# A change to a kernel

A Trainium2 kernel in raw Bass. Each change is traced through the code before it is run; then its result is given, and at the end why.

## The inputs

From the reference program:

~~~python
D_MODEL = 1024
BATCH = 1
SEQ = 256
DEPTH = 2
DEC_BATCH = 8
DEC_SEQ = 1
PAST_LEN = 1024
PAGE_SIZE = 128
HEAD_DIM = 128
ROPE_THETA = 500000.0
EPS = 1e-6
QBLK = 128
NEG = -1e30
N_EVEN = (DEPTH + 1) // 2
N_ODD = DEPTH // 2
A_HEADS = 4
A_QK_DIM = HEAD_DIM // 2
A_WIDTH = A_HEADS * HEAD_DIM
B_HEADS = 4
B_WIDTH = B_HEADS * HEAD_DIM
IDX_HEADS = 4
IDX_DIM = 64
IDX_TOPK = 256
C_HEADS = 4
C_WIDTH = C_HEADS * HEAD_DIM
CMP_BLK = 32
CMP_STRIDE = 16
CMP_HIDDEN = 256
SEL_BLK = 64
N_SEL = 16
C_WINDOW = 512
FORCE_BONUS = 1e4
D_PAIRS = ((128, 1), (512, 4), (2048, 16))
D_HEADS = 4
D_WIDTH = D_HEADS * HEAD_DIM
EVEN_SPLITS = (A_WIDTH, A_WIDTH, A_WIDTH, A_WIDTH, B_WIDTH, HEAD_DIM, HEAD_DIM, B_WIDTH, IDX_HEADS * IDX_DIM, IDX_DIM, IDX_HEADS)
E_EVEN = sum(EVEN_SPLITS)
ODD_SPLITS = (C_WIDTH, HEAD_DIM, HEAD_DIM, HEAD_DIM, HEAD_DIM, HEAD_DIM, HEAD_DIM, 3 * C_HEADS, C_WIDTH) + (D_WIDTH,) * (3 * len(D_PAIRS)) + (D_WIDTH,)
E_ODD = sum(ODD_SPLITS)
~~~

The reference program's inputs, by name, type and shape:

~~~text
x_prompt: float32 [1, 256, 1024]
x_sample: float32 [8, 1, 1024]
cache_a_k: float32 [1, 80, 128, 4, 2, 64]
cache_a_v: float32 [1, 80, 128, 4, 128]
cache_b_k: float32 [1, 80, 128, 128]
cache_b_v: float32 [1, 80, 128, 128]
cache_b_idx: float32 [1, 80, 128, 64]
cache_c_cmp_k: float32 [1, 80, 128, 128]
cache_c_cmp_v: float32 [1, 80, 128, 128]
cache_c_sel_k: float32 [1, 80, 128, 128]
cache_c_sel_v: float32 [1, 80, 128, 128]
state_c_win_k: float32 [1, 8, 512, 128]
state_c_win_v: float32 [1, 8, 512, 128]
state_d_k0: float32 [1, 8, 128, 4, 128]
state_d_v0: float32 [1, 8, 128, 4, 128]
state_d_k1: float32 [1, 8, 512, 4, 128]
state_d_v1: float32 [1, 8, 512, 4, 128]
state_d_k2: float32 [1, 8, 1024, 4, 128]
state_d_v2: float32 [1, 8, 1024, 4, 128]
page_table: int32 [8, 8]
pre_norm: float32 [2, 1024]
post_norm: float32 [2, 1024]
w_in_even: float32 [1, 1024, 3652]
w_out_even: float32 [1, 1024, 1024]
diff_lambda: float32 [1, 4, 64]
w_in_odd: float32 [1, 1024, 6924]
w_out_odd: float32 [1, 1024, 1024]
cmp_pos: float32 [1, 2, 32, 128]
cmp_w1: float32 [1, 2, 32, 128, 256]
cmp_w2: float32 [1, 2, 256, 128]
~~~

## The kernel

This version passes the check below. Parts that the changes do not touch are left out, as marked.

~~~python
import math
from contextlib import ExitStack
import numpy as np
import concourse.bass as bass
from concourse import mybir
F32 = mybir.dt.float32
I32 = mybir.dt.int32
ALU = mybir.AluOpType
ACT = mybir.ActivationFunctionType
AX = mybir.AxisListType
D = 1024
KT = D // 128
HD = 128
H = 4
NB = 8
# ... lines 16 to 33 left out
CB, CS, CH = 32, 16, 256
NC_S, NC_P = 63, 15
NSEL = 17
WIN = 512
TOPK_P, TOPK_S = 64, 256
# ... lines 39 to 97 left out
        self.full, self.free, self.view, self.banks = full, free, view, banks
        self.made = self.read = 0
    def claim(self, k=1):
        at = self.made % self.banks
        self.made += k
        self.filling = self.view[:, at * 512:(at + k) * 512]
        return max(0, self.made - self.banks)
    def arrive(self, k=1):
        at = self.read % self.banks
        self.read += k
        self.reading = self.view[:, at * 512:(at + k) * 512]
        return self.read
def ap(view, *dims, at=0):
    return bass.AP(view.tensor, view.offset + at, [list(view.ap[0])] + [list(d) for d in dims])
def build(nc, ins, outs):
    ctx = ExitStack()
    with ctx:
# ... lines 115 to 117 left out
        def sem(name):
            if name not in sems:
                sems[name] = ctx.enter_context(nc.semaphore(name))
            return sems[name]
# ... lines 122 to 125 left out
        ring = sb("ring", [128, SLOTS * SLOT])
        Z = sb("Z", [128, 3 * E_ODD])
# ... lines 128 to 142 left out
        PT = sb("PT", [128, 768])
        BM = sb("BM", [128, 384])
# ... lines 145 to 148 left out
        posT = sb("posT", [128, 64])
        W2 = sb("W2", [128, 2, 2, HD])
        bias1 = sb("bias1", [128, 2, 2])
# ... lines 152 to 163 left out
        T = Ring(sem("T_full"), sem("T_free"), psum[:, 0:1024], 2)
        S = Ring(sem("S_full"), sem("S_free"), psum[:, 1024:2048], 2)
        P = Ring(sem("P_full"), sem("P_free"), psum[:, 2048:3072], 2)
        O = Ring(sem("O_full"), sem("O_free"), psum[:, 3072:4096], 2)
        items, place, released = [], {}, {}
        def item(name, queue, parts):
            place[name] = (len(items) % SLOTS, None)
            items.append((name, queue, parts))
# ... lines 172 to 178 left out
        def weights(kind, l, w, cs):
            for c, n in cs:
                src = w[0].rearrange("(k p) n -> p k n", p=128)[:, :, c:c + n]
                item(f"{kind}{l}_{c}", "sp", [("w", src, n)])
        def gathered(name, cache, cols, per_slot):
# ... lines 184 to 193 stand in the diff
        for i, c in enumerate(chunks(0)):
# ... lines 195 to 206 stand in the diff
        weights("wout", 0, w_out[0], [(0, 512), (512, 512)])
# ... lines 208 to 215 stand in the diff
            item(n + "_0", "sp", [("full", ins[w][0].rearrange("b (p r) d -> p b (r d)", r=4))])
        for kv in "kv":
            for g, (_, d) in enumerate(PAIRS):
                src = ins[f"state_d_{kv}{g}"][0].rearrange("b (n j) h e -> n j b (h e)", j=d)[:, 0]
                item(f"d{kv}_{g}", "sp", [("rows", src, DN[g])])
        weights("wout", 1, w_out[1], [(0, 512), (512, 512)])
        order = {n: i for i, (n, _, _) in enumerate(items)}
        arrival, arrived = {}, {}
        for i, (n, queue, parts) in enumerate(items):
            s = f"slot_{'loaded' if queue == 'sp' else 'gathered'}{i % SLOTS}"
            arrived[s] = arrived.get(s, 0) + 16 * len(parts)
            arrival[n] = (sem(s), arrived[s])
        def slot_of(name):
            s = order[name] % SLOTS
            return ring[:, s * SLOT:(s + 1) * SLOT]
        level, seen, marks, latest = {}, {}, {}, [None, 0]
        def count(s, by=1):
            level[s.name] = level.get(s.name, 0) + by
            latest[:] = [s, level[s.name]]
            return level[s.name]
        def due(who, name, k=1):
            seen[who, name] = seen.get((who, name), 0) + k
            return seen[who, name]
        def mark(name, s, value):
            marks[name] = (s, value)
        def release(name, s, value):
            released[name] = (s, value)
# ... lines 243 to 245 left out
        rowsT = Z[:, R0:R0 + 8208]
        Y = [Z[:, R0 + t * D:R0 + (t + 1) * D] for t in range(3)]
        kc_rows = Z[:, R0 + 8208:R0 + 8208 + 1024]
        hid = xT[:, :, :].rearrange("p k c -> p (k c)")[:, 0:1024]
        hid2 = xT[:, :, :].rearrange("p k c -> p (k c)")[:, 1024:2048]
        kept_keys = SM[:, :, :].rearrange("p a c -> p (a c)")[0:8, 512:1536]
        preps, units = {0: [], 1: []}, {0: [], 1: []}
# ... lines 253 to 325 left out
        def stream(eng, i, name, parts):
# ... lines 327 to 329 left out
            for part in parts:
                if part[0] == "w":
                    _, src, n = part
                    eng.dma_start(ap(slot[:, 0:1], [n, KT], [1, n]), src).then_inc(arrived, 16)
                elif part[0] == "full":
                    _, src = part
                    a, b = src.shape[1:]
                    eng.dma_start(ap(slot[:, 0:1], [b, a], [1, b]), src).then_inc(arrived, 16)
                elif part[0] == "rows":
                    _, src, n = part
# ... lines 340 to 383 left out
        for name, n in [(f"d_{kv}{g}", 512) for g in range(3) for kv in "kv"] + [("c_win_k", 128), ("c_win_v", 128)]:
            src, dst = ins["state_" + name], outs["s_" + name]
            old, new = src.shape[2], dst.shape[2]
            kept = new - 1
            for b in range(NB):
                m = kept * n // 16
                MOVES.append((bass.AP(dst.tensor, dst.offset + b * new * n, [[m, 16], [1, m]]),
                              bass.AP(src.tensor, src.offset + (b * old + old - kept) * n, [[m, 16], [1, m]])))
        block = ctx.enter_context(nc.Block())
        @block.tensor
        def _(pe):
            mm = nc.tensor.matmul
# ... lines 396 to 434 stand in the diff
                for _ in range(n):
                    if next(steps, "end") == "end":
                        break
            def second(kv, hid, step, nb, n):
# ... lines 439 to 464 left out
            def decode_rows(w, n):
                pe.wait_ge(P.free, P.claim())
                out = P.filling
                for k in range(KT):
                    g = 32 * (k % 4)
                    last = mm(out[g:g + 32, 0:n], xTs[:, k, :], w[:, k * n:(k + 1) * n], start=k < 4, stop=k >= 4)
                last.then_inc(P.full, 1)
            def decode_sum(n):
                pe.wait_ge(sem("partials"), due("pe", "partials"))
# ... lines 474 to 480 stand in the diff
                    w = slot_of(f"win{l}_{c}")
# ... lines 482 to 487 stand in the diff
                    between(i)
                decode_sum(cs[-1][1])
            def project_out(l, tile_done):
                ws = []
                for c in (0, 512):
                    pe.wait_ge(*arrival[f"wout{l}_{c}"])
# ... lines 494 to 524 left out
            def output(u, n):
# ... lines 526 to 535 left out
                pe.wait_ge(T.free, T.made)
# ... lines 537 to 545 left out
            def attention(l, us, n0, between):
                for i in range(len(us) + 1):
                    for p in preps[l]:
                        if p["at"] == FIRST_UNIT[n0] + i and i < len(us):
                            do_prep(l, p)
# ... lines 551 to 557 stand in the diff
                for j in (0, 1):
# ... lines 559 to 570 left out
                pe.wait_ge(T.free, T.made)
# ... lines 572 to 581 left out
            def dec_query(z, q, w, k, wk):
# ... lines 583 to 589 left out
                pe.wait_ge(T.free, T.made)
            def dec_own_key(w):
# ... lines 592 to 598 stand in the diff
                    pe.wait_ge(sem("dec_mask"), due("pe", "dec_mask"))
                    for half in range(2):
                        mm(out[0:32, half * 512:(half + 1) * 512], C("e32", 8),
                           SR[0:8, half * 512:(half + 1) * 512], start=True, stop=False)
                jobs = [(b, half) for b in range(NB) for half in range(tiles // 4)]
                filled = [None] * len(jobs)
                for i in range(len(jobs) + 1):
                    if i < len(jobs):
                        b, half = jobs[i]
                        pe.wait_ge(*arrival[f"{name}_{b // per_slot}"])
                        slot = slot_of(f"{name}_{b // per_slot}")
                        pe.wait_ge(T.free, T.claim())
                        tp = T.filling
                        for j in range(4):
                            c = (b % per_slot) * tiles * w + (half * 4 + j) * w
                            last = tr(tp[0:w, j * 128:(j + 1) * 128], slot[:, c:c + w])
                        last.then_inc(T.full, 1)
                        filled[i] = T.made
# ... lines 617 to 622 stand in the diff
                                  KTs[0:w, (i - 1) % 2, :], start=b == 0 and not masked, stop=b == NB - 1)
                        if i < len(jobs):
                            last.then_inc(sem("keys_used"), 1)
                last.then_inc(S.full, 2)
            def dec_probs_T(rows, tiles):
# ... lines 628 to 644 left out
            def dec_values(name, per_slot, tiles, z, v):
# ... lines 646 to 655 left out
                mm(out[0:32, 0:HD], PNT[0:8, 0, 0:32], z[0:8, v:v + HD], start=False, stop=True).then_inc(O.full, 1)
# ... lines 657 to 659 left out
            def dec_shared(z, name, per_slot, tiles, q, k, v, masked, new_query, vper):
                if new_query:
                    dec_query(z, q, HD, k, HD)
                else:
# ... lines 664 to 666 left out
                    pe.wait_ge(T.free, T.made)
                dec_own_key(HD)
                dec_scores(name + "k", per_slot, tiles, HD, masked)
# ... lines 670 to 677 stand in the diff
                        b, rq = i // 2, i % 2
                        pe.wait_ge(T.free, T.claim())
                        tp = T.filling
                        for j in range(4):
                            c = b * 1024 + (rq * 4 + j) * 128
                            last = tr(tp[:, j * 128:(j + 1) * 128], slot[:, c:c + 128])
                        last.then_inc(T.full, 1)
                    release(f"rows{kv}_{half}", T.full, T.made)
                pe.wait_ge(T.free, T.made)
            def broadcast_query(zs, q, b):
                pe.wait_ge(O.free, O.claim())
                out = O.filling
                mm(out[:, :], ap(C("one8", 8)[:, b:b + 1], [0, 128]), zs[0:8, q:q + 512],
                   start=True, stop=True).then_inc(O.full, 1)
# ... lines 692 to 698 left out
            for l in (0, 1):
                z, zs = zt[l], zt[l][2]
                if l == 0:
                    def between(i):
                        if i == 2:
                            pe.wait_ge(sem("own_a"), due("pe", "own_a"))
                            pe.wait_ge(O.free, O.claim())
# ... lines 706 to 714 stand in the diff
                    pe.wait_ge(O.free, O.claim())
# ... lines 716 to 725 stand in the diff
                    for half in range(2):
                        last = mm(out[0:8, half * 512:(half + 1) * 512], small[0:32, 16:24],
# ... lines 728 to 730 left out
                    out = O.filling
# ... lines 732 to 746 stand in the diff
                        tp = T.filling
                        for j in range(4):
# ... lines 749 to 763 stand in the diff
                    pe.wait_ge(sem("pd_pairs"), due("pe", "pd_pairs"))
                    pe.wait_ge(O.free, O.claim())
                    out = O.filling
                    for b in range(NB):
                        pe.wait_ge(*arrival[f"av_{b}"])
# ... lines 769 to 773 left out
                        release(f"av_{b}", sem("av_used"), b + 1)
# ... lines 775 to 780 left out
                    mm(out[0:32, 0:1], C("e32", 8), small[0:8, 50:51], start=True, stop=True).then_inc(O.full, 1)
                    dec_shared(zs, "b", 4, 8, EVEN["qb"], EVEN["kb"], EVEN["vb"], True, True, 4)
                else:
                    def between(i):
                        if i != CMP_AT:
                            return
                        pe.wait_ge(P.free, P.made - 2)
                        pe.wait_ge(T.free, T.claim())
                        tp = T.filling
                        for j in range(4):
                            c = ODD["kcr"] if j < 2 else ODD["vcr"]
                            last = tr(tp[:, j * 128:(j + 1) * 128], z[j % 2][:, c:c + 128])
                        last.then_inc(T.full, 1)
# ... lines 794 to 801 stand in the diff
                        tp = T.filling
# ... lines 803 to 809 stand in the diff
                    for b in range(NB):
                        last = mm(out[0:32, 0:NC_S], QD[:, b, :], kcT[:, b, 0:NC_S], start=b == 0, stop=b == NB - 1)
# ... lines 812 to 846 left out
                    for g in range(3):
# ... lines 848 to 855 left out
                        if g < 2:
                            last.then_inc(sem("dv_used"), 1)
                            release(f"dv_{g}", sem("dv_used"), g + 1)
# ... lines 859 to 864 left out
                pe.wait_ge(T.free, T.made)
# ... lines 866 to 869 left out
                if l == 0:
                    to_xT(1, "xn", lambda t, k: PD[:, k * 128:(k + 1) * 128], 2)
                    pe.wait_ge(T.free, T.made)
        @block.scalar
# ... lines 874 to 891 stand in the diff
                copy(PT[:, 0:n], pp[:, 0:n]).then_inc(P.free, 1)
                eng.wait_ge(P.free, count(P.free))
# ... lines 894 to 911 stand in the diff
                    .then_inc(sem("squares"), 1)
# ... lines 913 to 916 left out
            def to_xT(t):
                n = TOK[t][1]
                for half in range(2):
# ... lines 920 to 925 left out
                    copy(dst, ap(tp[:, 0:1], [128, 4], [1, n])).then_inc(T.free, 1)
                    eng.wait_ge(T.free, count(T.free))
            def rows_out(dst, n):
                eng.wait_ge(P.full, P.arrive())
                pp = P.reading
# ... lines 931 to 943 left out
            def project(l, between):
                cs = chunks(l)
                z = zt[l]
                for i in range(len(cs) + 1):
                    if i < len(cs):
                        c, n = cs[i]
                        rows_out(z[0][:, c:c + n], n)
                    if i:
                        cp, np_ = cs[i - 1]
                        rows_out(z[2][0:8, cp:cp + np_], np_)
                        mark(("z", l, i - 1), *latest)
                    if i < len(cs):
                        rows_out(z[1][:, c:c + n], n)
                        partials(n)
                    if i:
                        for name in GATES[l].get(i - 1, ()):
                            gate(l, name)
                    if i < len(cs):
                        between(i)
# ... lines 963 to 980 left out
            def exps(u, n):
                eng.wait_ge(*marks[("s", n)])
                nk = u["nk"]
                for m in range(u["maps"]):
                    x = SM[:, n % 2, m * nk:(m + 1) * nk]
                    signal, by = (sem("exp_a" if u["kind"] == "a" else "probs"), 1) if m == u["maps"] - 1 else (sem("act_chain"), 1)
                    act(x, x, ACT.Exp, scale=-1.0, bias=stat[:, (n % 2) * 4 + m:(n % 2) * 4 + m + 1],
                        accum_out=stat[:, 64 + (n % 4) * 4 + m:65 + (n % 4) * 4 + m]).then_inc(signal, by)
                    eng.wait_ge(signal, count(signal, by))
            def probs_T(u, n):
                blocks = u["pmaps"] * u["kt"]
                for i0 in range(0, blocks, 4):
# ... lines 993 to 995 left out
                    if i0 == 0 and n:
# ... lines 997 to 1008 stand in the diff
            def dec_query(w, with_key, dense=True):
                eng.wait_ge(T.full, T.arrive())
                tp = T.reading
                copy(ap(QD[0:w, 0, 0:1], [36, NB], [1, H]), ap(tp[0:w, 0:1], [1, NB], [8, H]))\
                    .then_inc(sem("act_chain"), 1)
                eng.wait_ge(sem("act_chain"), count(sem("act_chain")))
                signal, by = (sem("act_chain"), 1) if with_key else (T.free, 1)
                copy(ap(QF[0:w, 0:1], [4, NB], [1, H]), ap(tp[0:w, 0:1], [1, NB], [8, H])).then_inc(signal, by)
                eng.wait_ge(signal, count(signal, by))
                if with_key:
                    copy(KN[0:w, :], tp[0:w, 32:40]).then_inc(T.free, 1)
                    eng.wait_ge(T.free, count(T.free))
            def dec_scores(tiles, w):
                n = NB * tiles // 4
                base = seen.get(("act", "keys_used"), 0)
                for i in range(n):
                    eng.wait_ge(T.full, T.arrive())
                    tp = T.reading
                    if i >= 2:
                        eng.wait_ge(sem("keys_used"), base + i - 1)
                    copy(KTs[0:w, i % 2, :], tp[0:w, :]).then_inc(T.free, 1)
                    eng.wait_ge(T.free, count(T.free))
                seen["act", "keys_used"] = base + n - 1
# ... lines 1032 to 1043 left out
            def dec_new(rows, n, s):
                eng.wait_ge(T.full, T.arrive())
                tp = T.reading
                copy(PNT[:, 0:n, 0:rows], ap(tp[0:8, 0:1], [rows, n], [1, rows])).then_inc(T.free, 1)
# ... lines 1048 to 1050 left out
            def dec_shared(tiles, n, new_query):
                if new_query:
                    dec_query(HD, True)
                else:
                    eng.wait_ge(T.full, T.arrive())
                    tp = T.reading
                    copy(KN[:, :], tp[:, 0:8]).then_inc(T.free, 1)
                    eng.wait_ge(T.free, count(T.free))
                dec_scores(tiles, HD)
# ... lines 1060 to 1067 stand in the diff
                        copy(ap(rowsT[:, b * 1024 + rq * 4:b * 1024 + rq * 4 + 1], [1, 4], [8, 128]),
                             ap(tp[:, 0:1], [128, 4], [1, 128])).then_inc(T.free, 1)
                        eng.wait_ge(T.free, count(T.free))
# ... lines 1071 to 1074 left out
            copy(posT[:, :], tp[:, 0:64]).then_inc(T.free, 1)
# ... lines 1076 to 1082 left out
            cache_rows(0)
            for l in (0, 1):
                z, zs = zt[l], zt[l][2]
                if l == 1:
                    eng.wait_ge(sem("out0"), 16 * len(OUTS0))
# ... lines 1088 to 1096 stand in the diff
                        w = 512 if j < 2 else 256
                        if j == 0:
# ... lines 1099 to 1109 stand in the diff
                        copy(kcT[:, half * 4:half * 4 + 4, 0:NC_S],
                             ap(tp[:, 0:1], [128, 4], [1, NC_S])).then_inc(T.free, 1)
# ... lines 1112 to 1118 stand in the diff
                    tp = T.reading
                    copy(SA[:, :], tp[:, :]).then_inc(T.free, 1)
# ... lines 1121 to 1123 left out
                else:
                    def between(i):
                        if i != CMP_AT:
                            return
                        eng.wait_ge(T.full, T.arrive())
                        tp = T.reading
                        copy(QK[:, 5, :], tp[:, :]).then_inc(T.free, 1)
# ... lines 1131 to 1137 stand in the diff
                                act(x, x, ACT.Tanh, scale=GELU_C).then_inc(signal, by)
                                eng.wait_ge(signal, count(signal, by))
                        eng.wait_ge(T.full, T.arrive())
                        tp = T.reading
                        copy(kcTp[:, 0:NC_P], tp[:, 0:NC_P]).then_inc(T.free, 1)
                        eng.wait_ge(T.free, count(T.free))
# ... lines 1144 to 1150 left out
                    copy(ap(PD[0:NC_S, 0:1], [36, NB], [1, H]), ap(tp[0:NC_S, 0:1], [4, NB], [1, H]))\
                        .then_inc(sem("act_chain"), 1)
                    eng.wait_ge(sem("act_chain"), count(sem("act_chain")))
# ... lines 1154 to 1165 left out
                    for g in range(3):
                        n = DN[g]
                        signal, by = (T.free, 1) if g == 2 else (sem("act_chain"), 1)
# ... lines 1169 to 1176 left out
                            .then_inc(sem("act_chain"), 1)
                        eng.wait_ge(sem("act_chain"), count(sem("act_chain")))
# ... lines 1179 to 1196 left out
        def _(eng):
# ... lines 1198 to 1217 left out
                eng.wait_ge(sem("hid"), due("dve", "hid"))
# ... lines 1219 to 1225 left out
                eng.sem_inc(sem("gelu_in"), 1)
                count(sem("gelu_in"))
# ... lines 1228 to 1281 left out
            def score_a(b):
                eng.wait_ge(*arrival[f"ak_{b}"])
                slot = slot_of(f"ak_{b}")
                eng.wait_ge(O.full, O.arrive())
                o = O.reading
                kv3 = ap(slot[:, 0:1], [512, ROWS], [1, 512])
                tt(kv3, kv3, ap(o[:, 0:1], [0, ROWS], [1, 512]), mul).then_inc(O.free, 1)
                eng.wait_ge(O.free, count(O.free))
                V.tensor_reduce(ap(SA[:, b * 8:b * 8 + 1], [64, ROWS], [1, 8]),
                                ap(slot[:, 0:1], [512, ROWS], [64, 8], [1, 64]), AX.X, add)\
                    .then_inc(sem("dve_chain"), 1)
                eng.wait_ge(sem("dve_chain"), count(sem("dve_chain")))
                release(f"ak_{b}", *latest)
            def soft(u, n):
# ... lines 1296 to 1300 left out
                step = 512 if u["kind"] == "a" else nk
                for m in range(u["maps"]):
                    signal, by = (S.free, u["banks"]) if m == u["maps"] - 1 else (sem("dve_chain"), 1)
# ... lines 1304 to 1359 left out
            def attention(l, us, n0, between=lambda: None):
                for i in range(len(us) + 2):
                    if i < len(us):
                        soft(us[i], n0 + i)
                        between()
                    if 1 <= i <= len(us) and us[i - 1]["kind"] == "a":
                        combine(us[i - 1], n0 + i - 1)
                    if i >= 2:
                        finish(us[i - 2], n0 + i - 2, l)
# ... lines 1369 to 1375 left out
            def fill(steps, n=1000):
                for _ in range(n):
                    if next(steps, "end") == "end":
                        break
# ... lines 1380 to 1407 left out
            def head_rows(kind, wide):
                eng.wait_ge(O.full, O.arrive())
                o = O.reading
                src = ap(o[0:32, 0:1], [128 if wide else 0, H], [1, 128])
# ... lines 1412 to 1488 left out
            for l in (0, 1):
                z, zs = zt[l], zt[l][2]
                n_chunks = len(chunks(l))
                for i in range(n_chunks):
# ... lines 1493 to 1497 left out
                    if l == 0 and i == 1:
                        tt(RT[0:8, 0:256], zs[0:8, 0:256], zs[0:8, 512:768], mul).then_inc(sem("dve_chain"), 1)
# ... lines 1500 to 1503 left out
                        tt(RT[0:8, 0:256], zs[0:8, 256:512], zs[0:8, 768:1024], mul).then_inc(sem("dve_chain"), 1)
# ... lines 1505 to 1510 left out
                        V.tensor_tensor_reduce(out=small[0:64, 0:8], in0=o[0:64, 0:8], in1=C("hm64", 64), scale=1.0,
# ... lines 1512 to 1519 stand in the diff
                        for kv in range(2):
# ... lines 1521 to 1523 left out
                            if kv == 0:
                                V.tensor_copy(BM[0:NC_P, 128:256], s[0:NC_P, 0:128]).then_inc(S.free, 2)
                                eng.wait_ge(S.free, count(S.free, 2))
                                rope(BM[0:NC_P, 128:129], 1, HD, 16, C("ropecp", NC_P))
                            else:
                                V.tensor_copy(VCp[0:NC_P, :], s[0:NC_P, 0:128]).then_inc(S.free, 2)
# ... lines 1530 to 1535 left out
                if l == 0:
# ... lines 1537 to 1541 left out
                        .then_inc(O.free, 1)
# ... lines 1543 to 1548 stand in the diff
                       0.0, None, ALU.max).then_inc(S.free, 2)
# ... lines 1550 to 1557 stand in the diff
                    s = S.reading
# ... lines 1559 to 1565 left out
                    filler = topk(work, TOPK_S, small[0:8, 52:60])
                    attention(0, units[0][0:8], 0, lambda: fill(filler, 2))
                    for t in (0, 1):
                        nk = 128 * (t + 1)
                        acc = SM[:, t, 0:nk]
                        for j in (0, 1):
                            eng.wait_ge(S.full, S.arrive())
                            s = S.reading
                            for i in (0, 1):
                                w = z[t][:, EVEN["wi"] + 2 * j + i:EVEN["wi"] + 2 * j + i + 1]
                                dst = acc if j + i == 0 else SM[:, t, 256:256 + nk]
                                signal, by = (S.free, 1) if i else (sem("dve_chain"), 1)
# ... lines 1578 to 1848 left out
def kernel(**inputs):
# ... lines 1850 to 1852 left out
    arrays, ins, outs = {}, {}, {}
# ... lines 1854 to 1856 left out
        ins[name] = nc.dram_tensor(f"in_{name}", a.shape, mybir.dt.from_np(a.dtype), kind="ExternalInput").ap()
    shapes = out_shapes()
    for name, shape in shapes:
        outs[name] = nc.dram_tensor(f"out_{name}", shape, F32, kind="ExternalOutput").ap()
# ... lines 1861 to 1863 left out
~~~

## The check

Each version is built for the chip and then run in the instruction-level simulator with its race detector on. The run must end, and the outputs must be finite and agree with the reference within bounds. A version can fail by a data race, a semaphore race, a deadlock, NaN or inf, wrong values, a read of memory that it has not written, or a refusal by the build. The simulator fills memory that was never written with NaN and refuses most reads of bytes that still belong to an earlier tile.

## Change 1, to the kernel above

~~~diff
--- before.py
+++ after.py
@@ -184,10 +184,9 @@
             for s in range(0, NB, per_slot):
                 item(f"{name}_{s // per_slot}", "pool",
                      [("gather", cache, b, (b - s) * ROWS * cols, ROWS * cols) for b in range(s, s + per_slot)])
-        def w1(tag, kv):
-            for half in range(2):
-                src = ins["cmp_w1"][0, kv, half * 16:half * 16 + 16].rearrange("r d h -> d r h")
-                item(f"{tag}{kv}_{half}", "sp", [("full", src)])
+        def w1(tag, kv, half):
+            src = ins["cmp_w1"][0, kv, half * 16:half * 16 + 16].rearrange("r d h -> d r h")
+            item(f"{tag}{kv}_{half}", "sp", [("full", src)])
         gathered("rows0", ins["cache_c_cmp_k"], HD, 4)
         def gathered_one(name, cache, b):
             item(f"{name}_{b}", "pool", [("gather", cache, b, 0, ROWS * 512)])
@@ -195,12 +194,14 @@
             weights("win", 0, w_in[0], [c])
             if i >= 2:
                 gathered_one("ak", ins["cache_a_k"], i - 2)
+        gathered_one("ak", ins["cache_a_k"], 6)
+        w1("w1s", 0, 0)
         gathered("idx", ins["cache_b_idx"], 64, 8)
-        gathered_one("ak", ins["cache_a_k"], 6)
         gathered_one("ak", ins["cache_a_k"], 7)
-        w1("w1s", 0)
+        w1("w1s", 0, 1)
         gathered("rows1", ins["cache_c_cmp_v"], HD, 4)
-        w1("w1s", 1)
+        w1("w1s", 1, 0)
+        w1("w1s", 1, 1)
         gathered("av", ins["cache_a_v"], 512, 1)
         gathered("bk", ins["cache_b_k"], HD, 4)
         gathered("bv", ins["cache_b_v"], HD, 4)
@@ -208,8 +209,9 @@
         for i, c in enumerate(chunks(1)):
             weights("win", 1, w_in[1], [c])
             if i == CMP_AT:
-                w1("w1p", 0)
-                w1("w1p", 1)
+                for kv in range(2):
+                    for half in range(2):
+                        w1("w1p", kv, half)
         gathered("ck", ins["cache_c_sel_k"], HD, 4)
         gathered("cv", ins["cache_c_sel_v"], HD, 4)
         for n, w in (("wk", "state_c_win_k"), ("wv", "state_c_win_v")):
@@ -396,39 +398,40 @@
             def tr(out, in_):
                 n = in_.shape[0]
                 return nc.tensor.transpose(out, in_, C("ident", n)[:, 0:n])
-            def folded(kv, tag, lhs, m):
-                pe.wait_ge(*arrival[f"{tag}{kv}_0"])
-                a = slot_of(f"{tag}{kv}_0")
-                pe.wait_ge(*arrival[f"{tag}{kv}_1"])
-                b = slot_of(f"{tag}{kv}_1")
-                pe.wait_ge(P.free, P.claim())
-                out = P.filling
-                for r in range(CB):
+            def folded(kv, tag, lhs, m, rs=range(CB)):
+                pe.wait_ge(T.free, T.claim())
+                out = T.filling
+                for r in rs:
+                    if r % 16 == 0:
+                        pe.wait_ge(*arrival[f"{tag}{kv}_{r // 16}"])
+                        w = slot_of(f"{tag}{kv}_{r // 16}")
                     g = 32 * (r % 4)
-                    last = mm(out[g:g + m, 0:CH], lhs(r), (a if r < 16 else b)[:, (r % 16) * CH:(r % 16 + 1) * CH],
-                              start=r < 4, stop=r >= CB - 4)
-                last.then_inc(P.full, 1)
+                    last = mm(out[g:g + m, 0:CH], lhs(r), w[:, (r % 16) * CH:(r % 16 + 1) * CH],
+                              start=r < rs[0] + 4, stop=r > rs[-1] - 4)
+                last.then_inc(T.full, 1)
                 pe.wait_ge(sem("hid_partials"), due("pe", "hid_partials"))
-                pe.wait_ge(P.free, P.claim())
-                out = P.filling
+                pe.wait_ge(T.free, T.claim())
+                out = T.filling
                 for h in range(2):
                     last = mm(out[:, h * 16:h * 16 + m], PT[:, 512 + h * 128:512 + (h + 1) * 128], C("fold")[:, 0:m],
                               start=True, stop=True)
-                last.then_inc(P.full, 1)
+                last.then_inc(T.full, 1)
             def compress(kv):
-                pe.wait_ge(*arrival[f"w1s{kv}_0"])
-                a = slot_of(f"w1s{kv}_0")
-                pe.wait_ge(*arrival[f"w1s{kv}_1"])
-                b = slot_of(f"w1s{kv}_1")
-                for h in range(2):
-                    pe.wait_ge(P.free, P.claim())
-                    hp = P.filling
-                    for r in range(CB):
-                        w = (a if r < 16 else b)[:, (r % 16) * CH + h * 128:(r % 16) * CH + h * 128 + 128]
-                        last = mm(hp[:, 0:512], w, ap(rowsT[:, r:r + 1], [CS, 512]), start=r == 0, stop=r == CB - 1)
-                        if r == CB - 1:
-                            last.then_inc(P.full, 1)
-                            release(f"w1s{kv}_0", P.full, P.made)
+                pe.wait_ge(P.free, P.claim(2))
+                out = P.filling
+                for r in range(CB):
+                    if r % 16 == 0:
+                        pe.wait_ge(*arrival[f"w1s{kv}_{r // 16}"])
+                        w = slot_of(f"w1s{kv}_{r // 16}")
+                    for h in range(2):
+                        last = mm(out[:, h * 512:(h + 1) * 512],
+                                  w[:, (r % 16) * CH + h * 128:(r % 16) * CH + h * 128 + 128],
+                                  ap(rowsT[:, r:r + 1], [CS, 512]), start=r == 0, stop=r == CB - 1)
+                        if r == 15 and h == 1:
+                            last.then_inc(sem("w1_used"), 1)
+                            release(f"w1s{kv}_0", sem("w1_used"), kv + 1)
+                        if r == CB - 1 and h == 1:
+                            last.then_inc(P.full, 2)
                             release(f"w1s{kv}_1", P.full, P.made)
                         yield
             def fill(steps, n=1000):
@@ -474,7 +477,7 @@
                 pe.wait_ge(P.free, P.claim())
                 out = P.filling
                 mm(out[0:8, 0:n], C("fold")[:, 0:8], PT[:, 0:n], start=True, stop=True).then_inc(P.full, 1)
-            def project(l, between):
+            def project(l, between, halfway=lambda i: None):
                 cs = chunks(l)
                 for i, (c, n) in enumerate(cs):
                     pe.wait_ge(*arrival[f"win{l}_{c}"])
@@ -482,6 +485,7 @@
                     prompt_rows(0, w, n)
                     if i:
                         decode_sum(cs[i - 1][1])
+                        halfway(i)
                     prompt_rows(1, w, n)
                     decode_rows(w, n)
                     release(f"win{l}_{c}", P.full, P.made)
@@ -551,7 +555,7 @@
                     if i < len(us):
                         scores(us[i], n0 + i)
                     if i:
-                        between()
+                        between(i)
                         output(us[i - 1], n0 + i - 1)
             def index_prompt():
                 z = zt[0]
@@ -592,7 +596,7 @@
                 pe.wait_ge(O.free, O.claim())
                 out = O.filling
                 mm(out[0:32, 0:8], QF[0:w, :], KN[0:w, :], start=True, stop=True).then_inc(O.full, 1)
-            def dec_scores(name, per_slot, tiles, w, masked):
+            def dec_scores(name, per_slot, tiles, w, masked, between=lambda: None):
                 pe.wait_ge(S.free, S.claim(2))
                 out = S.filling
                 if masked:
@@ -617,6 +621,7 @@
                         if b % per_slot == per_slot - 1 and half == tiles // 4 - 1:
                             release(f"{name}_{b // per_slot}", T.full, T.made)
                     if i:
+                        between()
                         b, half = jobs[i - 1]
                         pe.wait_ge(T.free, filled[i - 1])
                         last = mm(out[0:32, half * 512:(half + 1) * 512], QD[0:w, b, :],
@@ -670,8 +675,8 @@
                 dec_probs_T(32, [(r * 128, 128) for r in range(tiles)])
                 dec_new_T(32, 1)
                 dec_values(name + "v", vper, tiles, z, v)
-            def cache_rows(kv):
-                for half in range(2):
+            def cache_rows(kv, halves=(0, 1)):
+                for half in halves:
                     pe.wait_ge(*arrival[f"rows{kv}_{half}"])
                     slot = slot_of(f"rows{kv}_{half}")
                     for i in range(8):
@@ -706,9 +711,11 @@
                             out = O.filling
                             mm(out[0:64, 0:8], C("e64", 8), small[0:8, 32:40], start=True, stop=True)\
                                 .then_inc(O.full, 1)
-                        if i >= 2:
+                            broadcast_query(zs, 0, 0)
+                    def halfway(i):
+                        if i >= 3:
                             broadcast_query(zs, 0, i - 2)
-                    project(0, between)
+                    project(0, between, halfway)
                     pe.wait_ge(sem("roped"), due("pe", "roped"))
                     dec_query(zs, EVEN["qi"], 64, EVEN["ki"], 64)
                     dec_own_key(64)
@@ -716,10 +723,11 @@
                     out = O.filling
                     mm(out[0:32, 0:4], C("e32", 8), zs[0:8, EVEN["wi"]:EVEN["wi"] + 4],
                        start=True, stop=True).then_inc(O.full, 1)
-                    dec_scores("idx", 8, 8, 64, False)
                     broadcast_query(zs, 0, 6)
                     broadcast_query(zs, 0, 7)
-                    folded(0, "w1s", lambda r: posT[:, r:r + 1], 1)
+                    folded(0, "w1s", lambda r: posT[:, r:r + 1], 1, range(0, 16))
+                    filler = compress(0)
+                    dec_scores("idx", 8, 8, 64, False, lambda: fill(filler, 2))
                     pe.wait_ge(sem("relu_rows"), due("pe", "relu_rows"))
                     pe.wait_ge(S.free, S.claim(2))
                     out = S.filling
@@ -732,15 +740,23 @@
                     mm(out[0:8, 0:1], small[0:32, 16:24], SR[0:32, 1024:1025], start=True, stop=True)\
                         .then_inc(O.full, 1)
                     mark("index_rows", O.full, O.made)
-                    filler = compress(0)
-                    attention(0, units[0][0:8], 0, lambda: fill(filler, 5))
+                    folded(0, "w1s", lambda r: posT[:, r:r + 1], 1, range(16, 32))
+                    filler2 = compress(1)
+                    def compress_between(i):
+                        if i <= 4:
+                            fill(filler, 8)
+                        elif i <= 6:
+                            cache_rows(1, (i - 5,))
+                        elif i == 7:
+                            folded(1, "w1s", lambda r: posT[:, CB + r:CB + r + 1], 1, range(0, 16))
+                            fill(filler2, 8)
+                        else:
+                            fill(filler2, 8)
+                    attention(0, units[0][0:8], 0, compress_between)
                     index_prompt()
-                    fill(filler)
-                    cache_rows(1)
-                    folded(1, "w1s", lambda r: posT[:, CB + r:CB + r + 1], 1)
+                    fill(filler2, 16)
+                    folded(1, "w1s", lambda r: posT[:, CB + r:CB + r + 1], 1, range(16, 32))
                     second(0, hid, 512, NB, NC_S)
-                    filler = compress(1)
-                    fill(filler, 4)
                     pe.wait_ge(sem("kc_roped"), due("pe", "kc_roped"))
                     for half in range(2):
                         pe.wait_ge(T.free, T.claim())
@@ -749,15 +765,16 @@
                             b = half * 4 + j
                             last = tr(tp[:, j * 128:j * 128 + NC_S], kc_rows[0:NC_S, b * HD:(b + 1) * HD])
                         last.then_inc(T.full, 1)
+                    fill(filler2, 8)
                     pe.wait_ge(sem("topk_prompt"), due("pe", "topk_prompt"))
-                    attention(0, units[0][8:12], 8, lambda: fill(filler, 6))
+                    attention(0, units[0][8:12], 8, lambda i: fill(filler2, 6))
                     pe.wait_ge(sem("scores_a"), due("pe", "scores_a"))
                     pe.wait_ge(S.free, S.claim(2))
                     out = S.filling
                     for r in range(ROWS):
                         last = tr(out[0:64, r * 128:(r + 1) * 128], SA[:, r * 64:(r + 1) * 64])
                     last.then_inc(S.full, 2)
-                    fill(filler)
+                    fill(filler2)
                     dec_probs_T(64, [(r * 128, 128) for r in range(ROWS)])
                     dec_new_T(64, 1)
                     second(1, hid, 512, NB, NC_S)
@@ -794,8 +811,8 @@
                         pe.wait_ge(T.free, T.made)
                         for kv in range(2):
                             folded(kv, "w1p", lambda r: ap(QK[:, 5, kv * 256 + r:kv * 256 + r + 1], [CS, NC_P]), NC_P)
-                            release(f"w1p{kv}_0", P.full, P.made)
-                            release(f"w1p{kv}_1", P.full, P.made)
+                            release(f"w1p{kv}_0", T.full, T.made)
+                            release(f"w1p{kv}_1", T.full, T.made)
                             second(kv, BM[:, 0:80], 16, 1, NC_P)
                         pe.wait_ge(sem("kcp_roped"), due("pe", "kcp_roped"))
                         pe.wait_ge(T.free, T.claim())
@@ -803,7 +820,7 @@
                         tr(tp[:, 0:NC_P], BM[0:NC_P, 128:256]).then_inc(T.full, 1)
                     project(1, between)
                     pe.wait_ge(sem("roped"), due("pe", "roped"))
-                    attention(1, units[1], 12, lambda: None)
+                    attention(1, units[1], 12, lambda i: None)
                     dec_query(zs, ODD["qc"], HD, None, 0)
                     pe.wait_ge(S.free, S.claim(2))
                     out = S.filling
@@ -874,18 +891,13 @@
         def _(eng):
             act = nc.scalar.activation
             copy = nc.scalar.copy
-            def hidden(kv, n, out, one_bank):
+            def hidden(kv, hp, step, n, out, free, banks):
                 for h in range(2):
-                    if h == 0 or not one_bank:
-                        eng.wait_ge(P.full, P.arrive())
-                        hp = P.reading
-                    src = hp[:, h * 16:h * 16 + n] if one_bank else hp[:, 0:n]
-                    signal, by = (sem("act_chain"), 1) if one_bank and h == 0 else (P.free, 1)
-                    act(out[h], src, ACT.Identity, bias=bias1[:, kv, h:h + 1]).then_inc(signal, by)
+                    signal, by = (free, banks) if h else (sem("act_chain"), 1)
+                    act(out[h], hp[:, h * step:h * step + n], ACT.Identity, bias=bias1[:, kv, h:h + 1]).then_inc(signal, by)
                     eng.wait_ge(signal, count(signal, by))
                 eng.sem_inc(sem("hid"), 1)
                 count(sem("hid"))
-                eng.wait_ge(sem("gelu_in"), due("act", "gelu_in"))
             def partials(n):
                 eng.wait_ge(P.full, P.arrive())
                 pp = P.reading
@@ -894,18 +906,25 @@
                 eng.sem_inc(sem("partials"), 1)
                 count(sem("partials"))
             def hid_partials():
-                eng.wait_ge(P.full, P.arrive())
-                pp = P.reading
-                copy(PT[:, 512:512 + CH], pp[:, 0:CH]).then_inc(P.free, 1)
-                eng.wait_ge(P.free, count(P.free))
+                eng.wait_ge(T.full, T.arrive())
+                pp = T.reading
+                copy(PT[:, 512:512 + CH], pp[:, 0:CH]).then_inc(T.free, 1)
+                eng.wait_ge(T.free, count(T.free))
                 eng.sem_inc(sem("hid_partials"), 1)
                 count(sem("hid_partials"))
-            def position(kv):
+            def position(kv, half):
                 hid_partials()
-                eng.wait_ge(P.full, P.arrive())
-                pp = P.reading
-                copy(bias1[:, kv, :], ap(pp[:, 0:1], [16, 2])).then_inc(P.free, 1)
-                eng.wait_ge(P.free, count(P.free))
+                eng.wait_ge(T.full, T.arrive())
+                pp = T.reading
+                if half == 0:
+                    copy(bias1[:, kv, :], ap(pp[:, 0:1], [16, 2])).then_inc(T.free, 1)
+                    eng.wait_ge(T.free, count(T.free))
+                else:
+                    act(bias1[:, kv, 0:1], pp[:, 0:1], ACT.Identity, bias=bias1[:, kv, 0:1])\
+                        .then_inc(sem("act_chain"), 1)
+                    eng.wait_ge(sem("act_chain"), count(sem("act_chain")))
+                    act(bias1[:, kv, 1:2], pp[:, 16:17], ACT.Identity, bias=bias1[:, kv, 1:2]).then_inc(T.free, 1)
+                    eng.wait_ge(T.free, count(T.free))
             def norm(t, src):
                 n = TOK[t][1]
                 act(PD[0:n, 1024:2048], src[0:n], ACT.Square, accum_out=stat[0:n, 60 + t:61 + t])\
@@ -997,12 +1016,13 @@
                         eng.wait_ge(*marks[("o", n - 1)])
                     copy(PT[0:u["kw"], i0 * 128:(i0 + k) * 128], tp[0:u["kw"], 0:k * 128]).then_inc(T.free, 1)
                     eng.wait_ge(T.free, count(T.free))
-            def attention(l, us, n0):
+            def attention(l, us, n0, between=lambda i: None):
                 for i in range(len(us) + 1):
                     for p in preps[l]:
                         if p["at"] == FIRST_UNIT[n0] + i and i < len(us):
                             do_prep(l, p)
                     if i:
+                        between(i)
                         probs_T(us[i - 1], n0 + i - 1)
                     if i < len(us):
                         exps(us[i], n0 + i)
@@ -1060,8 +1080,8 @@
                 dec_exp(32, n)
                 dec_pd(tiles)
                 dec_new(32, 1, "dec_pd")
-            def cache_rows(kv):
-                for b in range(NB):
+            def cache_rows(kv, bs=range(NB)):
+                for b in bs:
                     for rq in range(2):
                         eng.wait_ge(T.full, T.arrive())
                         tp = T.reading
@@ -1088,9 +1108,20 @@
                 if l == 0:
                     project(0, lambda i: None)
                     dec_query(64, True)
+                    position(0, 0)
                     dec_scores(8, 64)
-                    position(0)
-                    attention(0, units[0][0:8], 0)
+                    position(0, 1)
+                    def compress_between(i):
+                        if i == 5:
+                            eng.wait_ge(P.full, P.arrive(2))
+                            hp = P.reading
+                            hidden(0, hp, 512, 512, [hid[:, 0:512], hid[:, 512:1024]], P.free, 2)
+                            cache_rows(1, range(0, 4))
+                        if i == 6:
+                            cache_rows(1, range(4, 8))
+                        if i == 7:
+                            position(1, 0)
+                    attention(0, units[0][0:8], 0, compress_between)
                     for j in range(3):
                         eng.wait_ge(T.full, T.arrive())
                         tp = T.reading
@@ -1099,11 +1130,10 @@
                             eng.wait_ge(*marks[("qk", 2)])
                         copy(QK[0:64, j, 0:w], tp[0:64, 0:w]).then_inc(T.free, 1)
                         eng.wait_ge(T.free, count(T.free))
-                    hidden(0, 512, [hid[:, 0:512], hid[:, 512:1024]], False)
+                    eng.wait_ge(sem("gelu_in"), due("act", "gelu_in"))
                     act(hid2, hid2, ACT.Tanh, scale=GELU_C).then_inc(sem("gelu_tanh"), 1)
                     eng.wait_ge(sem("gelu_tanh"), count(sem("gelu_tanh")))
-                    cache_rows(1)
-                    position(1)
+                    position(1, 1)
                     for half in range(2):
                         eng.wait_ge(T.full, T.arrive())
                         tp = T.reading
@@ -1112,7 +1142,10 @@
                         eng.wait_ge(T.free, count(T.free))
                     attention(0, units[0][8:12], 8)
                     dec_exp(64, 1025)
-                    hidden(1, 512, [hid[:, 0:512], hid[:, 512:1024]], False)
+                    eng.wait_ge(P.full, P.arrive(2))
+                    hp = P.reading
+                    hidden(1, hp, 512, 512, [hid[:, 0:512], hid[:, 512:1024]], P.free, 2)
+                    eng.wait_ge(sem("gelu_in"), due("act", "gelu_in"))
                     act(hid2, hid2, ACT.Tanh, scale=GELU_C).then_inc(sem("gelu_tanh"), 1)
                     eng.wait_ge(sem("gelu_tanh"), count(sem("gelu_tanh")))
                     eng.wait_ge(T.full, T.arrive())
@@ -1131,7 +1164,10 @@
                         eng.wait_ge(T.free, count(T.free))
                         for kv in range(2):
                             hid_partials()
-                            hidden(kv, NC_P, [BM[:, 0:NC_P], BM[:, 16:16 + NC_P]], True)
+                            eng.wait_ge(T.full, T.arrive())
+                            hp = T.reading
+                            hidden(kv, hp, 16, NC_P, [BM[:, 0:NC_P], BM[:, 16:16 + NC_P]], T.free, 1)
+                            eng.wait_ge(sem("gelu_in"), due("act", "gelu_in"))
                             for h in range(2):
                                 x = BM[:, 32 + 16 * h:32 + 16 * h + NC_P]
                                 signal, by = (sem("gelu_tanh"), 1) if h else (sem("act_chain"), 1)
@@ -1512,8 +1548,8 @@
                                                scalar=0.0, op0=mul, op1=add, accum_out=small[0:64, 11:12])\
                             .then_inc(O.free, 1)
                         eng.wait_ge(O.free, count(O.free))
-                    if l == 0 and i >= 2:
-                        score_a(i - 2)
+                    if l == 0 and 1 <= i <= 6:
+                        score_a(i - 1)
                     if l == 1 and i == CMP_AT - 1:
                         hx = [BM[:, 0:NC_P], BM[:, 16:16 + NC_P]]
                         x2 = [BM[:, 32:32 + NC_P], BM[:, 48:48 + NC_P]]
@@ -1543,6 +1579,8 @@
                     eng.wait_ge(O.free, count(O.free))
                     ts(small[0:32, 16:24], C("bm32", 32), small[0:32, 10:11], None, mul).then_inc(sem("dve_chain"), 1)
                     eng.wait_ge(sem("dve_chain"), count(sem("dve_chain")))
+                    score_a(6)
+                    score_a(7)
                     eng.wait_ge(S.full, S.arrive(2))
                     s = S.reading
                     ts(ap(SR[0:32, 0:1], [1, ROWS], [ROWS, 128]), ap(s[0:32, 0:1], [128, ROWS], [1, 128]),
@@ -1550,8 +1588,6 @@
                     eng.wait_ge(S.free, count(S.free, 2))
                     ts(SR[0:32, 1024:1025], small[0:32, 9:10], 0.0, None, ALU.max).then_inc(sem("relu_rows"), 1)
                     eng.wait_ge(sem("relu_rows"), count(sem("relu_rows")))
-                    score_a(6)
-                    score_a(7)
                     eng.sem_inc(sem("scores_a"), 1)
                     count(sem("scores_a"))
                     eng.wait_ge(S.full, S.arrive(2))
~~~

### Trace

1. The hunks, in order.
 - `w1` queues one half per call. The item list becomes `ak_6, w1s0_0, idx, ak_7, w1s0_1, rows1_0, rows1_1, w1s1_0, w1s1_1`.
 - The w1p items keep their order.
 - `folded` takes a range `rs` and moves from ring P to ring T.
 - `compress` claims both P banks, loops r outside h, and adds `w1_used`.
 - `project` gains `halfway`; PE `attention` passes i; `dec_scores` gains `between`; `cache_rows` takes halves.
 - The query broadcasts move in PE's program.
 - Layer 0 on PE: compress(0) runs under the idx scores and units 1 to 4, cache_rows(1) at i=5 and 6, compress(1) from i=7.
 - w1p is released on T.full.
 - ACT: `hidden`, `hid_partials`, `position` in halves, `between` in attention, `gelu_in` waits moved to callers.
 - DVE: score_a(i-1) for i=1..6, and score_a(6), score_a(7) before the S read.

2. Does `P.claim(2)` ever start at bank 1 and run past the view? Each project chunk claims prompt 0, prompt 1, decode rows and decode sum, so 4. The ak pattern (`i - 2` in the loop, then explicit 6 and 7) gives 8 chunks, so P.made is 32. compress(0) takes 32 to 34, with bank offset 0 and a wait of P.free >= 32. compress(1) takes 34 to 36 and waits 34. `folded` no longer moves P. ACT reads 32 and then `P.arrive(2)`, giving columns 0:1024, and frees 2. The parity agrees.

3. Do the generator steps cover the work? There are 32*2 = 64 yields. The idx scores have 16 jobs, so `between` runs for i=1..16 and takes 32 steps, ending at r=15, h=1. That step increments w1_used to 1 and releases w1s0_0. `folded(0, range(0,16))` has already read that slot on the same PE. Then `folded(0, range(16,32))` reads w1s0_1, and i=1..4 take 4*8 = 32 steps. Step 64 carries `then_inc(P.full, 2)` before its yield, so it is issued at i=4.
 compress(1): 8 at i=7, 8 at i=8, 16 after `index_prompt`, making 32 and w1_used = 2. Then 8, then 4*6 = 24, making 64. The final `fill(filler2)` finds the end.

4. Are the two interleaved accumulations safe? h=0 and h=1 write different 2 KiB banks, each with start only at r=0. The Trainium skill's PSUM page limits a start flag's clearing to the bank and quadrants written, so neither disturbs the other. T, S and O are other banks.

5. `folded` flags: for range(0,16), start holds for r=0..3 and stop for r=12..15; for range(16,32), r=16..19 and 28..31. Each g=32*(r%4) sees one start. The weight index is r%16, and w is set at r=0 and 16. Layer 1 uses both within one call. Each half is its own complete sum.

6. With m=1 only partitions 0, 32, 64 and 96 of a T bank are written, yet ACT copies `pp[:, 0:CH]` from all 128. Is there unwritten memory? cache_rows(0) ran earlier and filled `tp[:, j*128:(j+1)*128]` for j=0..3 on 128 partitions, 16 times across both banks. The other rows therefore hold finite older data. A start flag clears bits and not data. The fold constant is summed by partition modulo 32, judging from its use for decode rows, so the stale rows meet zeros. In layer 1 the same banks stay fully initialised.

7. Do the position halves add correctly? Half 0 copies columns 0 and 16 into bias1. Half 1 adds pp[:,0:1] and pp[:,16:17] through the ACTIVATE bias; input and bias are one-column fp32 and the output is SBUF. The half 0 copy was waited for on T.free. position(0,1) precedes hidden(0), and position(1,1) precedes hidden(1). Each ACT position consumes two T arrivals, matching two claims in `folded`.
 PT[:,512:768] could be overwritten while PE reads it. The second T.full of `folded` follows those PE reads, and ACT waits for it. At i=7 units of kind a with nk at most 256 appear to use low PT columns; their `pmaps` value is in omitted code.

8. T order through attention. PE at i: preps, scores, between, output. ACT at i: preps, between, probs_T, exps. At i=5 PE fills 8 T tiles from rows1_0 and ACT copies b=0..3 with two rq each, also 8. At i=6 the same with b=4..7. At i=7 both do two for the fold. Before that, ACT does `position(0, 0)` after dec_query and before dec_scores, exactly where PE calls `folded`. After the scores PE folds the second half before attention, and ACT does `position(0, 1)`. Later, three index_prompt tiles, two fold tiles, then two kc tiles stand in the same order on both.

9. rowsT is overwritten by cache_rows(1). Has compress(0) finished reading it? ACT at i=5 first does `eng.wait_ge(P.full, P.arrive(2))`, the completion of step 64. The Trainium skill's TensorE page says matmuls complete in program order, so all earlier reads are done. compress(1) starts after cache_rows's `pe.wait_ge(T.free, T.made)`. Both directions close.

10. hid is written earlier, at i=5. Its bytes are xT columns 0:1024. The layer 0 projection reads of xT ended before ACT drained P up to 32. DVE waits on `hid`. ACT waits on gelu_in only after its three index copies, then does the tanh. hidden(1) overwrites hid after ACT has copied the kc tiles, which PE issued after second(0). Nothing printed touches xT in between. Where `work` of the DVE top-k lies is omitted, so it cannot be excluded.

11. A circular wait at i=5? ACT needs PE step 64 from i=4. PE scores(5) comes before between(5) and needs S.free from a DVE soft on an earlier unit, which depends on exps already issued by ACT at i<=4. PE then waits for ACT's T copies, which ACT reaches after hidden(0). No cycle.

12. O order. PE: e64 and bq0 at between(2), bq1..bq5 at halfway(3)..(7), own key, e32, bq6, bq7. DVE: e64 in the own_a work, score_a(0) at i=1, ..., score_a(5) at i=6, the own key and e32 reads, then 6 and 7. Claims: bq1 makes 3 and waits O.free >= 1; bq5 makes 7 and waits 5; bq6 makes 10 and waits 8; bq7 makes 11 and waits 9. All of these come from DVE reads that do not need the later broadcast. The q columns 0:512 were complete by own_a.

13. Ring slots. SLOTS is in an omitted line. With rows0 at 0 and 1, win2 is 4, ak_0 is 5, win3 is 6, ak_1 is 7, up to win7 at 14, ak_5 at 15, ak_6 at 16, w1s0_0 at 17, idx at 18, ak_7 at 19, w1s0_1 at 20. ak_b is item 5+2b and its broadcast needs win_(b+2), item 4+2b, which is earlier. After the projection PE needs 17, 18, 20, then rows1, w1s1_0, w1s1_1, in list order; DVE takes 16 and 19 before its S read. No item needs a later one, so any slot count that can hold the pair w1s0_0 and idx works. The old order would have stalled `folded` before idx; the new list matches the new use.

14. Releases. w1_used is raised only by PE, to 1 then 2, matching `kv + 1`. w1p is released on T.full at T.made, after `folded`'s second claim, which follows all w1p reads. `hid` and `gelu_in` still alternate one for one; layer 1 waits for gelu_in at the same place as before. All PE attention callers take an argument, and ACT's default takes i.

15. Weighing. No printed line gives a race, missing count or cycle. The riskiest new access is ACT's early overwrite of rowsT at unit 5, closed by `eng.wait_ge(P.full, P.arrive(2))`. Next is the T-bank fold, closed by cache_rows(0) having filled both banks. What remains are omitted lines, among them the placement of `work` and the `pmaps` value of the kind a units. A pass is forecast.

Verdict before the run: it passes the check (chance of passing: 83 in 100).

### Result

The version passed the check.

## Why change 1 passed

A near version failed with a data race:

~~~text
RaceCondition: Single-core race (core 0)
WRITE(ring) without proper synchronization with prior op WRITE(ring) that updates slot_loaded2 to 144, but this WRITE only waited on slot_loaded2 >= 128. Both are SDMA packets (numbered per (queue, engine) ring, over the whole run, in the order their producers registered them): prior is packets on HWDGE queue of SP (qSPDynamicHW) engines 0,1,2,3,4,5,6,7,8,9,10,11,12,13,14,15 (#52 on engine 0); current is packets on HWDGE queue of SP (qSPDynamicHW) engines 0,1,2,3,4,5,6,7,8,9,10,11,12,13,14,15 (#55 on engine 0): same ring (engine 0), but no packet from #52 up to (not including) #55 carries DMB  [cut]
[cut]
~~~

From that version to this one:

~~~diff
--- before.py
+++ after.py
@@ -812,6 +812,6 @@
                         for kv in range(2):
                             folded(kv, "w1p", lambda r: ap(QK[:, 5, kv * 256 + r:kv * 256 + r + 1], [CS, NC_P]), NC_P)
-                            release(f"w1p{kv}_0", P.full, P.made)
-                            release(f"w1p{kv}_1", P.full, P.made)
+                            release(f"w1p{kv}_0", T.full, T.made)
+                            release(f"w1p{kv}_1", T.full, T.made)
                             second(kv, BM[:, 0:80], 16, 1, NC_P)
                         pe.wait_ge(sem("kcp_roped"), due("pe", "kcp_roped"))
~~~

The easiest place to break was the release of the w1p slots. `folded` now claims ring T, so it no longer moves `P.made`. `release(f"w1p{kv}_0", T.full, T.made)` and its twin name the fold's second claim. PE signals that only after its `pe.wait_ge(*arrival[...])` on both halves and all their matmuls, so the slot's next load follows both the earlier load and its reads.

The near version kept `P.full, P.made`. In it `P.made` is still the projection's value, met without any wait for w1p. The message shows the effect: a ring write waited for slot_loaded2 >= 128 while an earlier ring write raises it to 144. The gap is 16, one load, not waited for. The pair is likely a w1p half and the next load in its slot; the message names only `ring`. The two release lines are the whole difference. Before the change the same P lines were sound, because `folded` claimed P after its arrival waits.

Rule: where, as here, the loader waits for nothing but the slot's release, that release must be a count reached only after its reader waited for its load and made its last read of it (from the code). The Trainium skill's DMA page says that two DMAs through one engine are not ordered, which agrees with the message. The near version on a chip: not run.

The trace in hindsight. The forecast was right. Step 14 decided it: the w1p release stands "after `folded`'s second claim, which follows all w1p reads". It did not add that this count also covers the load's arrival, which is what the near version lost, and step 15 ranked the rowsT overwrite as riskier. The recounts hold: 32 P claims, 64 yields per compress, 16 score jobs, slots 17, 18 and 20. Step 6 (the fold constant), step 7 (PT columns), step 10 (where `work` lies) and step 13 (the slot count) rested on left-out lines or a guess. The pass settles those doubts for the simulator only.

To carry over. When a helper's matmuls move to another PSUM ring, check that every slot release after it names a count reached only after the wait for that slot's load and its last read.
